# A change to a kernel

A Trainium2 kernel in raw Bass. Each change is traced through the code before it is run; then its result is given, and at the end why.

## The inputs

From the reference program:

~~~python
D_MODEL = 1024
BATCH = 1
SEQ = 256
DEPTH = 1
GRID_W = 64
CTX_LEN = 256
N_HEADS = 4
D_KEY = D_MODEL // 2
D_VAL = D_MODEL
HEAD_K = D_KEY // N_HEADS
HEAD_V = D_VAL // N_HEADS
DECAY_RANK = 16
DECAY_TAU = 16.0
CHUNK = 64
D_CONV = D_MODEL
CONV_W = 3
D_FF = ((-(-8 * D_MODEL // 3)) + 255) // 256 * 256
EPS = 1e-6
IN_SPLITS = (D_KEY, D_KEY, D_VAL, D_VAL, 2 * DECAY_RANK, D_CONV, D_CONV, D_CONV, D_MODEL, D_MODEL)
N_IN = sum(IN_SPLITS)
Q_BLOCK = 128
D_FF_2 = 2816
FFN_RES_WEIGHT = 0.5
ADA_SUBLAYERS = 3
ADA_WIDTH = ADA_SUBLAYERS * 3 * D_MODEL
MLA_HEADS = 8
MLA_Q_RANK = 256
MLA_KV_RANK = 128
MLA_NOPE = 64
MLA_ROPE = 32
MLA_V = 64
ROPE_THETA = 10000.0
CA_HEADS = 8
CA_HEAD_DIM = 64
CA_LEFT_CHUNKS = 8
CA_BAND = CA_LEFT_CHUNKS + 1
MAX_REL_DIST = 256
CA_WIDTH = CA_HEADS * CA_HEAD_DIM
MLA_OUT_WIDTH = MLA_HEADS * MLA_V
W_IN_COLS = MLA_Q_RANK + MLA_KV_RANK + MLA_ROPE + 3 * CA_WIDTH + 2 * D_MODEL
NEG_INF = -1e30
_drawn_inputs = setup_inputs
def setup_inputs(seed=0):
    out = dict(first_inputs(seed))
    for name, value in second_inputs(seed + 1).items():
        if name != "x":
            out[name + "_2"] = value
    return out
def setup_inputs(seed=0):
    import zlib
    import numpy as np
    out = dict(_drawn_inputs(seed))
    spreads = {}
    factors = {'ctx': 2.909,
     'c_ctx': 4.092,
     'b_ada': 4.261,
     'g_mix': 6.292,
     'w_dec_up': 3.168,
     'b_dec': 38.377,
     'g_head': 64.0,
     'g_ffn': 29.118,
     'g_final': 2.794,
     'mla_q_norm_2': 8.0,
     'mla_kv_norm_2': 3.252,
     'rel_bias_2': 4.617,
     'ffn2_norm_2': 3.999}
    for name, (base, spread) in spreads.items():
        noise = np.random.default_rng([zlib.crc32(name.encode()), seed]).standard_normal(out[name].shape)
        drawn = base * np.exp(spread * noise) if base else spread * noise
        out[name] = __import__('jax').numpy.asarray(drawn.astype(out[name].dtype))
    for name, factor in factors.items():
        out[name] = (out[name] * factor).astype(out[name].dtype)
    return out
~~~

## The kernel

This version passes the check below. Parts that the changes do not touch are left out, as marked.

~~~python
import math
from contextlib import ExitStack
import concourse.bass as bass
from concourse import mybir
F32 = mybir.dt.float32
F32R = mybir.dt.float32r
U32 = mybir.dt.uint32
I32 = mybir.dt.int32
ALU = mybir.AluOpType
ACT = mybir.ActivationFunctionType
AX = mybir.AxisListType
P = 128
D = 1024
T = 256
TT = T // P
KD = D // P
EPS = 1e-6
H1, HK, HV = 4, 128, 256
RANK = 16
CH = 64
NC = T // CH
DFF = 2816
NF = DFF // 256
H2 = 8
NOPE, ROPE, VD = 64, 32, 64
HR = ROPE // 2
QH = NOPE + ROPE
NEG = -1e30
# ... lines 29 to 35 stand in the diff
P1 = ([("dd", 0)] + [("k", n) for n in range(2)] + [("v", n) for n in range(4)] + [("q", n) for n in range(2)]
      + [(s, n) for n in range(4) for s in ("cb", "cc", "ch")] + [("g", n) for n in range(4)]
      + [("conv_out", n) for n in range(4)] + [(s, n) for s in ("ga", "gb") for n in range(4)]
      + [("gla_out", n) for n in range(4)] + [("mix_out", n) for n in range(4)])
P2 = ([("ql", 0), ("kl", 0), ("cq", 0), ("cq", 1), ("uq", 0), ("ck", 0), ("ck", 1), ("ukv", 0), ("cv", 0), ("cv", 1)]
      + [(s, n) for s in ("ga2", "gb2") for n in range(4)]
      + [("bra", n) for n in range(2)] + [("brb", n) for n in range(2)] + [("out2", n) for n in range(4)])
N1, N2, NFF = len(P1), len(P2), 3 * NF
BASE_FFN = [N1, N1 + NFF, N1 + 2 * NFF + N2]
BASE_P2 = N1 + 2 * NFF
UNITS = N1 + 3 * NFF + N2
DUAL = ("dd", "k", "v")
U_K, U_V, U_Q, U_CB = (P1.index((s, 0)) for s in ("k", "v", "q", "cb"))
TOKEN_MAJOR = ("v", "g", "mix_out", "ql", "kl", "cv", "out2")
def unit_banks(base, plan):
    banks, held, before = [], {}, []
    for n, (kind, m) in enumerate(plan):
        if n == 0:
            b = [0]
        elif kind in DUAL:
            b = [4, 7] if n % 2 == 0 else [5, 6]
        elif kind in ("uq", "ukv"):
            b = [0, 1, 2, 3]
        elif kind in ("bra", "brb"):
            b = [4, 5] if m % 2 == 0 else [6, 7]
        else:
            b = [4 + n % 2]
        before.append(sorted({held[x] for x in b if x in held}))
        for x in b:
            held[x] = n
        banks.append(b)
    return banks, before
BANKS1, BEFORE1 = unit_banks(0, P1)
BANKS2, BEFORE2 = unit_banks(0, P2)
DVE_EVACS = ("ch", "g", "gla_out", "mix_out", "bra", "brb", "out2")
def evac_counts(plan, start_act, start_dve):
    a, v, out = start_act, start_dve, []
    for kind, _ in plan:
        if kind in DVE_EVACS:
            v += 1
            out.append(("dve", v))
        else:
            a += 1
# ... lines 79 to 100 left out
def ada_pos(n):
    return n if n < NADA1 else n - NADA1 if n < ADA_P2 else n - ADA_P2
GATE_UNITS = [0, 12, 24, 36, 48]
NORM_UNITS = {2: (4, 8), 3: (16, 20), 4: (28, 32), 5: (40, 44)}
# ... lines 105 to 108 left out
BROWS = 48 + 72
ADA2_STEP = [1, 3, 5, 7, 9, 11, 12, 13, 14, 15, 16, 17]
def build(nc, a, out):
    with ExitStack() as ctx:
        def sb(name, shape, dt=F32):
            return ctx.enter_context(nc.sbuf_tensor(name, shape, dt))
        def sem(name):
            return ctx.enter_context(nc.semaphore(name))
        X = sb("X", [P, TT, D])
        raw = [sb(f"raw{i}", [P, KD * UC]) for i in range(RING)]
        whi = [sb(f"whi{i}", [P, KD * UC], F32R) for i in range(RING)]
        wlo = [sb(f"wlo{i}", [P, KD * UC], F32R) for i in range(RING)]
        ada_raw = sb("ada_raw", [P, KD, UC])
# ... lines 122 to 127 left out
        ones = sb("ones", [P, P])
        twin = [ctx.enter_context(nc.psum_tensor(f"twin{i}", [P, 2, 512], F32)) for i in range(4)]
        bank = [twin[i // 2][:, i % 2, :] for i in range(8)]
# ... lines 131 to 140 left out
        ident = at(85, P)
# ... lines 142 to 150 left out
        bcol = cols(BROWS)
        c3 = cols(KD, 3)
        shift = cols(2, KD)
        scale = cols(2, KD)
# ... lines 155 to 164 left out
        alpha = trig.rearrange("p (g h c) -> p g h c", g=8, h=2)
        acc = at(0, 20 * UC)
        GR = at(20, D)
        ada0 = [at3(8 * j, KD, UC) for j in range(8)]
        ctxX = at3(64, TT, D)
        craw = at3(81, 3, KD)
        vrows = at(82, P)
        brows = at(82.5, P)
        dd_out = at(20, P)
        ada_flat = ada_raw[:, :, :].rearrange("p k n -> p (k n)")
        ada_half = ada_flat.rearrange("p (k n) -> p k n", k=4)
        c_wide = ada_flat[:, 0:KD * 32].rearrange("p (k s) -> p k s", k=KD)
        start_rows = [ada_flat[:, 256 + P * q:384 + P * q] for q in range(4)]
        dd_w = ada_flat[:, 768:768 + KD * P].rearrange("p (k w) -> p k w", k=KD)
        v_l = at3(24, TT, D)
        on = v_l
        v_c = at3(32, TT, D)
        sigb = at3(32, KD, T)
        qT1 = at3(40, H1, T)
        kT1 = at3(44, H1, T)
        siga = at3(40, KD, T)
        kTc = at3(48, H1, T)
        Eb = [at(52 + 2 * g, 512) for g in range(4)]
        Lb = [at(60 + 2 * g, 512) for g in range(4)]
        Qb = [at(12 + 2 * g, 512) for g in range(4)]
        k_tokc = [at3(52 + 2 * g, TT, 2, P) for g in range(4)]
        k_tok = [at3(kb, TT, 2, P) for kb in (48, 50, 44, 46)]
        scT = [at3(68 + 2 * x, TT, 2, P) for x in range(2)]
        later_S = [[at(kb, 512) for kb in kbs] for kbs in ((32, 34, 36), (38, 8, 10))]
        Mc, Ml = [at(81, 512), at(68, 512)], [at(83, 512), at(70, 512)]
        Xr = at3(52, TT, D)
        msk64 = at(72, 512)
        ones256 = at(74, 256)
        causal = [at(75, P), at(75.5, P)]
        ghb = at(76, HV)
        wdec = at3(77, 2, 512)
        T0, T1 = at(81, 512), at(83, 512)
        yT = X[:, :, :].rearrange("p t d -> p (t d)").rearrange("p (k t) -> p k t", k=KD)
        Xf = X[:, :, :].rearrange("p t d -> p (t d)")
        cbS = [Xf[:, 0:512], at(77, 512)]
        ccS = [Xf[:, 512:1024], at(79, 512)]
        uS, yS = Xf[:, 1024:1536], Xf[:, 1536:2048]
        finrow = [at(52, D), at(56, D)]
# ... lines 208 to 213 stand in the diff
        aF, bF = at(60, 512), at(62, 512)
        xg = at3(44, TT, D)
        qf = at3(24, TT, H2, QH)
        kf = at3(30, TT, H2, QH)
        vm = at3(36, TT, H2 * VD)
        qlS = at3(40, TT, QR)
        klS = at3(42, TT, KVR + ROPE)
        latF = at3(32, 3, T)
        Pb = [at(40, 512), at(42, 512)]
        qT2 = at3(44, H2, T)
        kT2 = at3(52, H2, T)
        caq = at3(60, 4, T)
        cak = at3(64, 4, T)
        cav = at3(68, TT, 512)
        Ur = at(64, 2048)
        U = at3(72, H2, T)
        st2 = int(80 * KB)
        mx = arena[:, st2:st2 + 8].rearrange("p (a b) -> p a b", a=2)
        sm = arena[:, st2 + 8:st2 + 40].rearrange("p (a b) -> p a b", a=4)
        rin = arena[:, st2 + 40:st2 + 72].rearrange("p (a b) -> p a b", a=4)
        ss2 = arena[:, st2 + 72:st2 + 76]
        rs2 = arena[:, st2 + 76:st2 + 80]
        inv = arena[:, st2 + 80:st2 + 96]
        ang = arena[:, st2 + 96:st2 + 128]
        nrd = arena[:, st2 + 128:st2 + 160]
        posi = arena[:, st2 + 160:st2 + 162]
        posf = arena[:, st2 + 162:st2 + 164]
        siga2 = at3(24, KD, T)
        sigb2 = at3(44, KD, T)
        osb = at3(32, TT, 512)
        osb2 = at3(40, TT, 512)
        pT = [T0, T1]
        rot = [arena[:, (81 * KB) + 256 * n:(81 * KB) + 256 * n + 256].rearrange("p (t h r) -> p t h r", t=TT, h=H2)
               for n in range(4)]
        landed = [sem(f"landed{i}") for i in range(RING)]
        hi_ready = sem("hi_ready")
        lo_ready = sem("lo_ready")
        unit_used = sem("unit_used")
        act_evac = sem("act_evac")
        dve_evac = sem("dve_evac")
        act_chain = sem("act_chain")
        dve_chain = sem("dve_chain")
        pool_chain = sem("pool_chain")
        ada_landed = sem("ada_landed")
        ada_landed_p = sem("ada_landed_p")
        ada_mac = sem("ada_mac")
        start_ada = [sem(f"start_ada{j}") for j in range(8)]
        c_in = sem("c_in")
        c_silu = sem("c_silu")
        vec_in = sem("vec_in")
        x_in = [sem("x_in0"), sem("x_in1")]
        dec_in = sem("dec_in")
        xr_in = sem("xr_in")
        u_in = sem("u_in")
        u_turned = sem("u_turned")
        pos_in = sem("pos_in")
        gr_in = sem("gr_in")
        ident_done = sem("ident_done")
        start_mm = sem("start_mm")
        start_row = sem("start_row")
        start_cols = sem("start_cols")
        c_zero = sem("c_zero")
        start_mod = sem("start_mod")
        consts = sem("consts")
# ... lines 278 to 283 stand in the diff
        x_ready = sem("x_ready")
        sq_done = sem("sq_done")
        rstd_done = sem("rstd_done")
        xn_done = sem("xn_done")
        tr_done = sem("tr_done")
        h_done = sem("h_done")
        h_dve = sem("h_dve")
        hhi_done = sem("hhi_done")
        hlo_done = sem("hlo_done")
        zd_mm = sem("zd_mm")
        z_abs = sem("z_abs")
        z_log = sem("z_log")
        z_min = sem("z_min")
        scan_done = sem("scan_done")
        d_done = sem("d_done")
        ex_done = sem("ex_done")
        eq_done = sem("eq_done")
        ek_done = sem("ek_done")
        ktc_tr = sem("ktc_tr")
        ktc_sb = sem("ktc_sb")
        kt_tr = sem("kt_tr")
        kt_sb = sem("kt_sb")
        s0_mm = sem("s0_mm")
        s0_ready = sem("s0_ready")
        kv_mm = sem("kv_mm")
        v_add = sem("v_add")
        s_scaled = sem("s_scaled")
        qm_done = sem("qm_done")
        sc_mm = sem("sc_mm")
        sc_ready = sem("sc_ready")
        ox_mm = sem("ox_mm")
        tap_done = sem("tap_done")
        osq_done = sem("osq_done")
        orstd_done = sem("orstd_done")
        on_done = sem("on_done")
        sig_done = sem("sig_done")
        v_done = sem("v_done")
        vhi_done = sem("vhi_done")
        vlo_done = sem("vlo_done")
        yb_done = sem("yb_done")
        gt_done = sem("gt_done")
        ont_tr = sem("ont_tr")
        onhi_done = sem("onhi_done")
        onlo_done = sem("onlo_done")
# ... lines 328 to 340 left out
        sqg_piece = sem("sqg_piece")
# ... lines 342 to 401 left out
        def cview(w, c0, n=UC):
            return w.rearrange("(k p) n -> p k n", p=P)[:, :, c0:c0 + n]
        def unit_source(kind, n):
# ... lines 405 to 411 left out
            if kind in first:
                w, c0 = first[kind]
                width = P if kind == "dd" else UC
                return cview(w, c0 + UC * n, width), KD, width
# ... lines 416 to 423 left out
        def ada_source(n):
            if ADA_P2 <= n < ADA_LAST:
                blk, c0 = ADA[n - n % 2]
                k = 4 * (n % 2)
                return a["w_ada_2"][0].rearrange("(p k) n -> p k n", k=KD)[:, k:k + 4, c0:c0 + 2 * UC]
            blk, c0 = ADA[n]
            w = a["w_ada"][0] if blk == 0 else a["w_ada_2"][0]
            return w.rearrange("(p k) n -> p k n", k=KD)[:, :, c0:c0 + UC]
# ... lines 432 to 434 left out
        def _(sp):
# ... lines 436 to 444 left out
            def load_ffn(f):
# ... lines 446 to 457 left out
                def step(i, m):
                    load(u0 + 2, i, w_in[:, :, piece(UC, i, UC, UC)], KD)
                    load(u0 + 3, i, w_in[:, :, piece(UC, i, DFF + UC, UC)], KD)
                    load(u0 + 4, i, w_out[:, piece(2, i, 0, 2), :], 2)
                    if f < 2:
# ... lines 463 to 469 left out
                        sp.dma_start(ada_raw[:], w[:, :, piece(UC, i, c0 - UC * m, UC)]).then_inc(ada_landed, 16)
                    elif m in LAST_STEPS and i == m:
                        load_ada(ADA_LAST + LAST_STEPS.index(m))
                load(u0, 0, w_in[:, :, 0:UC], KD)
                load(u0 + 1, 0, w_in[:, :, DFF:DFF + UC], KD)
# ... lines 475 to 480 left out
            def load_start(j):
                sp.dma_start(ada0[j], a["w_ada"][0].rearrange("(p k) n -> p k n", k=KD)[:, :, UC * j:UC * j + UC])\
# ... lines 483 to 535 left out
        def norm_bank(n, b):
            return {0: (1, 2, 1, 2), 1: (4, 7, 4, 7), 2: (5, 6, 7, 2), 5: (4, 6, 7, 2)}.get(n, (4, 5, 6, 2))[b]
        def column_bank(n):
            return 7 if n in (3, 4) else 3
        def gate_bank(r):
            return {0: 6, 3: 2}.get(r, 4)
# ... lines 542 to 547 left out
        def head_group(n2, half):
            return {6: half, 7: 2 + half, 8: 4 + half, 9: 6 + half}.get(n2)
# ... lines 550 to 572 left out
        def _(pool):
            n_chain = [0]
            def link(ins):
                n_chain[0] += 1
                ins.then_inc(pool_chain, 1)
                pool.wait_ge(pool_chain, n_chain[0])
# ... lines 579 to 611 left out
            def twice_norm():
                for t in range(TT):
# ... lines 614 to 619 left out
                    pool.wait_ge(sqg_piece, 2 * t + 1)
# ... lines 621 to 624 left out
                    pool.wait_ge(sqg_piece, 2 * t + 2)
# ... lines 626 to 640 left out
            link(nc.gpsimd.memset(ident, 0.0))
            nc.gpsimd.affine_select(out=ident, in_=ident, compare_op=ALU.not_equal, fill=1.0, base=0,
                                    pattern=[[-1, P]], channel_multiplier=1).then_inc(ident_done, 1)
            nc.gpsimd.memset(one, 1.0)
            nc.gpsimd.memset(ones[:], 1.0)
# ... lines 646 to 699 left out
        @block.scalar
        def _(act):
            n_chain = [0]
            def link(ins):
                n_chain[0] += 1
                ins.then_inc(act_chain, 1)
                act.wait_ge(act_chain, n_chain[0])
            def run(o, i, f=ACT.Copy, **kw):
                return nc.scalar.activation(o, i, f, **kw)
            def split(u, i=0, count=1):
                if isinstance(i, int) and u + 3 * i >= UNITS:
                    return
                act.wait_ge(landed[ring(u)], landings(u, i))
                if not isinstance(i, int) or u + 3 * i >= RING:
                    act.wait_ge(unit_used, lin(3, i, u - RING + 1))
                run(whi[ring(u)][:], raw[ring(u)][:]).then_inc(hi_ready, count)
            def squares(n):
                for t in range(TT):
                    c = 2 * n + t
                    if n < 2:
                        act.wait_ge(x_in[n], 16)
                        run(wlo[1 + n][:, D * t:D * t + D], (ctxX if n == 0 else X)[:, t, :], ACT.Square,
                            accum_out=ss[:, c:c + 1]).then_inc(sq_done, 1)
                        continue
                    act.wait_ge(x_ready, (0 if n == 2 else 4) + t + 1)
                    run(XN[:, t, D - UC:D], X[:, t, D - UC:D], ACT.Square, scale=float(D) ** -0.5,
                        accum_out=ss[:, c:c + 1]).then_inc(sq_done, 1)
            def partial_squares(n):
                act.wait_ge(x_part, 3 if n == 2 else 6)
                for t in range(TT):
                    ins = run(XN[:, t, 0:D - UC], X[:, t, 0:D - UC], ACT.Square, scale=float(D) ** -0.5,
                              accum_out=ss[:, PARTIAL[n] + t:PARTIAL[n] + t + 1])
                ins.then_inc(part_done, 1)
            def piece_squares(f):
                for t in range(TT):
                    for x in range(2):
                        j, cs = 2 * t + x, slice(512 * x, 512 * x + 512)
                        act.wait_ge(x_piece, 4 * f + j + 1)
                        run(XN[:, t, cs], X[:, t, cs], ACT.Square, scale=float(D) ** -0.5,
                            accum_out=part8[:, j:j + 1]).then_inc(sq_piece, 1)
                        if f == 0:
                            act.wait_ge(xg_piece, j + 1)
                            run(at(32 + 2 * j, 512), xg[:, t, cs], ACT.Square, scale=float(D) ** -0.5,
# ... lines 743 to 748 stand in the diff
                               bias=shift[:, 0, k:k + 1], scale=scale[:, 0, k:k + 1])
                for k in range(KD):
                    if k % 4 < 2:
                        act.wait_ge(tr_done, 4 * n + k // 2 + 1)
                        affine(k, h).then_inc(h_done, 1)
                        act.wait_ge(h_done, h_count(n, k))
                    else:
                        act.wait_ge(h_dve, h_count(n, k))
                    run(hi[:, k, :], h[:, k, :]).then_inc(hhi_done, 1)
            def start_quarter(q):
                h, ks = start_h[1][q], slice(2 * q, 2 * q + 2)
                act.wait_ge(start_mod, q + 1)
                act.wait_ge(tr_done, start_turned(0, q))
                for m in range(2):
                    k = 2 * q + m
                    ins = run(h[:, m, :], bank[norm_bank(0, q)][:, T * m:T * m + T], ACT.Identity,
                              bias=shift[:, 1, k:k + 1], scale=scale[:, 1, k:k + 1])
                ins.then_inc(h_done, 1)
                act.wait_ge(h_done, q + 1)
                run(B_hi[:, ks, :], h).then_inc(hhi_done, 1)
                act.wait_ge(h_dve, q + 1)
                run(A_hi[:, ks, :], start_h[0][q]).then_inc(hhi_done, 1)
            def conv_high(n):
                act.wait_ge(v_done, n + 1)
                run(B_hi[:, 2 * n:2 * n + 2, :], uS.rearrange("p (m t) -> p m t", m=2)).then_inc(vhi_done, 1)
            def evac1(u):
                kind, n = P1[u]
                eng, count = EV1[u]
                b = BANKS1[u]
                act.wait_ge(unit_used, u + 1)
                two = slice(2 * n, 2 * n + 2)
                b3 = [bank[x][:].rearrange("p (m t) -> p m t", m=2) for x in b]
                if kind == "dd":
                    run(dd_out, bank[0][:, 0:P]).then_inc(act_evac, 1)
                elif kind == "k":
                    run(kT1[:, two, :], b3[0])
                    run(kTc[:, two, :], b3[1]).then_inc(act_evac, 1)
                elif kind == "v":
                    run(v_l[:, :, UC * n:UC * n + UC], b3[0])
                    run(v_c[:, :, UC * n:UC * n + UC], b3[1]).then_inc(act_evac, 1)
                elif kind == "q":
                    run(qT1[:, two, :], b3[0], scale=float(HK) ** -0.5).then_inc(act_evac, 1)
                elif kind in ("cb", "cc"):
# ... lines 792 to 809 left out
            def conv_tap(n):
                act.wait_ge(dve_evac, EV1[P1.index(("ch", n))][1])
                for m in range(2):
                    c = VEC["w_conv"] + KD + 2 * n + m
                    ins = run(yS[:, T * m:T * m + T], uS[:, T * m:T * m + T], scale=vec[:, c:c + 1])
# ... lines 815 to 825 left out
            def soft_part(g):
                act.wait_ge(z_abs, 2 * g + 4)
                for v in (Eb[g], Lb[g], Eb[g + 1], Lb[g + 1]):
                    ins = run(v, v, ACT.Exp, scale=-1.0)
# ... lines 830 to 832 left out
            def decays(g):
# ... lines 834 to 837 left out
                run(E[:, :, lo] if d == 0 else E[:, :, hi], R[:, :, hi] if d == 0 else R[:, :, lo], ACT.Exp,
                    scale=1.0 / 16).then_inc(ex_done, 1)
                act.wait_ge(d_done, g + 1)
                run(alpha[:, g], alpha[:, g], ACT.Exp, scale=1.0 / 16)
                run(Qb[g], Ml[g % 2], ACT.Exp, scale=1.0 / 16)
                run(Lb[g], Ml[g % 2], ACT.Exp, scale=-1.0 / 16).then_inc(eq_done, 1)
# ... lines 844 to 849 left out
            def scale_state(g, n):
# ... lines 851 to 854 left out
                for h in range(2):
                    v = S[:, HV * h:HV * h + HV]
                    ins = run(v, v, scale=alpha[:, g, h, c:c + 1])
# ... lines 858 to 920 left out
            def second():
# ... lines 922 to 925 left out
                def evac2(n2):
# ... lines 927 to 942 left out
                    if kind == "cv":
                        run(cav[:, :, UC * n:UC * n + UC], b3).then_inc(act_evac, 1)
# ... lines 945 to 965 left out
                for n2 in range(N2):
# ... lines 967 to 972 left out
                    if n2 == 3:
                        act.wait_ge(lat_tr, 1)
                        for k in range(2):
                            c = VEC["mla_q_norm_2"] + k
                            run(latF[:, k, :], bank[6][:, T * k:T * k + T], scale=vec[:, c:c + 1])
                        act.wait_ge(lat_tr, 2)
                        c = VEC["mla_kv_norm_2"]
                        run(latF[:, 2, :], bank[7][:, 0:T], scale=vec[:, c:c + 1]).then_inc(lat_f, 1)
                        act.wait_ge(lat_f, 1)
                        run(B_hi[:, 0:3, :], latF).then_inc(lat_hi, 1)
                    for half in range(2):
# ... lines 984 to 989 left out
                        if slot is not None and slot < NJ:
# ... lines 991 to 995 left out
                            for x, h in enumerate(heads):
                                v = Pb[j % 2][:, K * x:K * x + K]
                                ins = run(v, v, ACT.Exp, bias=mx[:, j % 2, x:x + 1], scale=-1.0,
# ... lines 999 to 1029 left out
            run(bcol, bank[6][:, P:P + BROWS]).then_inc(vec_done, 1)
# ... lines 1031 to 1066 left out
            piece_squares(2)
            for t in range(TT):
                act.wait_ge(frs_done, 2 + t + 1)
                act.wait_ge(xg_piece, 4 + t + 1)
                run(XN[:, t, 512:D], xg[:, t, 512:D], scale=rstd[:, 14 + t:15 + t]).then_inc(out_act, 1)
        @block.tensor
        def _(pe):
            def mm(o, l, r, start, stop, **kw):
                return nc.tensor.matmul(o, l, r, start=start, stop=stop, **kw)
            def three(o, w, x, stat_w, first, last, **kw):
                (wh, wl), (xh, xl) = w, x
                for j, (p, q) in enumerate(((wh, xh), (wh, xl), (wl, xh))):
                    l, r = (p, q) if stat_w else (q, p)
                    ins = mm(o, l, r, first and j == 0, last and j == 2, **kw)
                return ins
            def step_product(u, o, x, half, token_major, k, start, w0=None, check=True):
                s = ring(u)
                wh = whi[s][:].rearrange("p (k w) -> p k w", k=KD)
                wl = wlo[s][:].rearrange("p (k w) -> p k w", k=KD)
                ms = slice(P * half, P * half + P)
                if token_major:
                    w, xx = (wh[:, k, :], wl[:, k, :]), (x[0][:, k, ms], x[1][:, k, ms])
                else:
                    ws = ms if w0 is None else slice(w0, w0 + P)
                    w, xx = (wh[:, k, ws], wl[:, k, ws]), (x[0][:, k, :], x[1][:, k, :])
                return three(o, w, xx, not token_major, start, k == KD - 1, skip_group_check=not check)
            def product(u, o, x, half, token_major, w0=None):
                for k in range(KD):
                    ins = step_product(u, o, x, half, token_major, k, k == 0, w0)
                return ins
            def first_product(u, o, x, halves, token_major, low, before, w0=None):
                each = 1 if low is hlo_done else 2
                for b in range(KD // each):
                    pe.wait_ge(low, before + b + 1)
                    for half in range(halves):
                        for k in range(each * b, each * b + each):
                            ins = step_product(u, o[:, T * half:T * half + T], x, half, token_major, k,
                                               k == 0 and half == 0, w0, False)
                return ins
            A, B = (A_hi, A_lo), (B_hi, B_lo)
            def keep_warm(b, count):
                for _ in range(count):
                    mm(bank[b][:, 0:P], ones[:], ones[:], True, True)
# ... lines 1110 to 1116 stand in the diff
                        for kk in range(2):
                            k = 2 * b + kk
                            c = T * kk + P * t
                            ins = nc.tensor.transpose(bank[norm_bank(n, b)][:, c:c + P], src[:, t, P * k:P * k + P],
# ... lines 1121 to 1127 stand in the diff
                pe.wait_ge(gr_in, 16 * (r + 1))
                for x in range(2):
                    c = UC * ada_pos(g0) + 512 * x
                    ins = mm(bank[gate_bank(r) + x][:], ones[:], acc[:, c:c + 512], True, True)
# ... lines 1132 to 1143 stand in the diff
                    pe.wait_ge(evac_sem[eng], count)
            def decay_products(g0):
                if g0 == 0:
                    pe.wait_ge(dec_in, 128)
                    pe.wait_ge(consts, 1)
                    pe.wait_ge(act_evac, EV1[0][1])
                else:
                    pe.wait_ge(z_min, 2 * g0)
                for g in (g0, g0 + 1):
                    d, p, order = gla_pass(g)
                    for h in range(2):
                        for i in range(4):
                            r, c = slice(32 * i, 32 * i + 32), HK * (2 * p + h)
                            o = T * (g % 2) + P * h
                            ins = mm(bank[i][:, o:o + P], wdec[r, d, c:c + HK], dd_out[r, :], True, True)
                ins.then_inc(zd_mm, 4)
            def turn_keys(g, src, done):
                src = pair3(src)
                for t in range(TT):
                    for h in range(2):
                        c = P * (2 * t + h)
                        ins = nc.tensor.transpose(bank[g][:, c:c + P], src[:, h, P * t:P * t + P], ident)
                ins.then_inc(done, 1)
            def ctx_state(g):
                d, p, order = gla_pass(g)
                pe.wait_ge(ktc_sb, g + 1)
                if g >= 2:
                    pe.wait_ge(s0_ready, g - 1)
                for h in range(2):
                    c = HV * (2 * p + h)
                    for t in range(TT):
                        ins = mm(bank[6 + g % 2][:, HV * h:HV * h + HV], k_tokc[g][:, t, h, :], v_c[:, t, c:c + HV],
                                 t == 0, t == TT - 1)
                ins.then_inc(s0_mm, 1)
            def chunk_state(g, n):
                d, p, order = gla_pass(g)
                c = order[n]
                t, off = c // 2, CH * (c % 2)
                rows = slice(off, off + CH)
                pe.wait_ge(kt_sb, g + 1)
                if n:
                    pe.wait_ge(v_add, kv_order(g, n - 1))
                elif g < 2:
# ... lines 1187 to 1189 left out
                for h in range(2):
                    v0 = HV * (2 * p + h)
                    ins = mm(bank[6 + g % 2][:, HV * h:HV * h + HV], k_tok[g][rows, t, h, :],
                             v_l[rows, t, v0:v0 + HV], True, True)
                ins.then_inc(kv_mm, 1)
            def scores(g):
# ... lines 1196 to 1199 left out
                for h in range(2):
                    for c in range(NC):
                        for x in range(2):
# ... lines 1203 to 1205 left out
                            ins = mm(bank[6 + g % 2][r0:r0 + CH // 2, c0:c0 + ni], k3[:, h, js:js + CH // 2],
                                     q3[:, h, i0:i0 + ni], True, True)
                ins.then_inc(sc_mm, 1)
            def inside_chunks(g):
                d, p, order = gla_pass(g)
                pe.wait_ge(sc_ready, g + 1)
                for t in range(TT):
                    for h in range(2):
                        c = HV * (2 * p + h)
                        mm(bank[2 * t + p][:, HV * h:HV * h + HV], scT[g % 2][:, t, h, :], v_l[:, t, c:c + HV],
                           d == 0 and h == 0, False, skip_group_check=True)
            def between_chunks(g):
# ... lines 1218 to 1220 left out
                for t in range(TT):
                    for h in range(2):
                        for c in (2 * t, 2 * t + 1):
                            S = state(g, order.index(c))
                            off = CH * (c % 2)
                            ins = mm(bank[2 * t + p][off:off + CH, HV * h:HV * h + HV],
# ... lines 1227 to 1269 left out
            def ffn(f):
                u0, n0 = BASE_FFN[f], NF * f
                def up_step(u, b, half, k):
# ... lines 1273 to 1278 left out
                    if k:
                        mm(o[:, 0:T], wl, A_hi[:, k, :], False, False, skip_group_check=True)
                        return mm(o[:], wh, pair, False, k == KD - 1, skip_group_check=True)
                    mm(o[:], wh, pair, True, False, skip_group_check=True)
                    return mm(o[:, 0:T], wl, A_hi[:, k, :], False, False, skip_group_check=True)
# ... lines 1284 to 1328 left out
            def second():
                def job(slot):
                    if slot < NJ:
# ... lines 1332 to 1335 left out
                        for x, h in enumerate(heads):
# ... lines 1337 to 1341 left out
                            ins = mm(bank[score_bank(slot)][:, K * x:K * x + K], l, r, True, True)
                        ins.then_inc(js_mm, 1)
                    if 2 <= slot < NJ + 2:
# ... lines 1345 to 1348 left out
                        for c in range(4):
                            ins = nc.tensor.transpose(bank[7][:, P * c:P * c + P], Pb[j % 2][:, P * c:P * c + P], ident)
                        ins.then_inc(jt_mm, 1)
                    if 3 <= slot < NJ + 3:
# ... lines 1353 to 1357 left out
                        for x, h in enumerate(heads):
                            for kt in range(t + 1):
                                c = P * (x * (t + 1) + kt)
                                ins = mm(o[:, VD * h:VD * h + VD], pT[j % 2][:, c:c + P], v[:, kt, VD * h:VD * h + VD],
                                         kt == 0, kt == t)
                        ins.then_inc(jo_mm, 1)
                def out_group(kk, m):
# ... lines 1365 to 1371 left out
                    for x in range(2):
                        for t in range(TT):
                            f0 = P * (2 * m + x)
                            ins = nc.tensor.transpose(b[:, T * x + P * t:T * x + P * t + P], o[:, t, f0:f0 + P], ident)
# ... lines 1376 to 1438 left out
            def after_half(n2, half, job, out_group):
                if n2 == 3 and half == 0:
                    pe.wait_ge(lat_n, 1)
                    for k in range(2):
                        for t in range(TT):
                            c = T * k + P * t
                            ins = nc.tensor.transpose(bank[6][:, c:c + P], qlS[:, t, P * k:P * k + P], ident)
                    ins.then_inc(lat_tr, 1)
                    pe.wait_ge(lat_n, 2)
                    for t in range(TT):
                        ins = nc.tensor.transpose(bank[7][:, P * t:P * t + P], klS[:, t, 0:KVR], ident)
                    ins.then_inc(lat_tr, 1)
                g = head_group(n2, half)
                if g is not None:
# ... lines 1453 to 1462 left out
                    for h in range(2):
                        for t in range(TT):
                            c = P * (2 * h + t)
                            ins = nc.tensor.transpose(bank[6 + g % 2][0:QH, c:c + P], src[:, t, 2 * (g % 4) + h, :],
                                                      ident)
# ... lines 1468 to 1476 left out
            def start_modulation(q):
# ... lines 1478 to 1481 left out
                for k in range(KD):
                    for i in range(4):
                        x, m = divmod(i, 2)
                        ins = mm(bank[3][32 * i:32 * i + 32, 0:P], c_wide[:, k, :],
                                 ada0[4 * x + q][:, k, P * m:P * m + P], k == 0, k == KD - 1)
                ins.then_inc(start_mm, 1)
            def turn_rows(q):
                pe.wait_ge(start_row, q + 1)
                nc.tensor.transpose(bank[3][:, T:T + P], start_rows[q], ident).then_inc(start_cols, 1)
            def start_turn(n, *quarters):
                src = norm_source(n)
                for t in range(TT):
                    pe.wait_ge(xn_done, 2 * n + t + 1)
                    for q in quarters:
                        if q >= 2:
                            pe.wait_ge((h_done, h_dve)[n], q - 1)
                        for m in range(2):
                            k = 2 * q + m
                            c = T * m + P * t
                            ins = nc.tensor.transpose(bank[norm_bank(n, q)][:, c:c + P], src[:, t, P * k:P * k + P],
                                                      ident)
                        if t == TT - 1:
                            ins.then_inc(tr_done, 1)
            def decay_quarter(q):
# ... lines 1506 to 1510 left out
                for m in range(2):
                    k = 2 * q + m
                    for i in range(4):
                        x, th = 1 - i // 2, i % 2
                        ins = mm(bank[0][32 * i:32 * i + 32, 0:P], dd_w[:, k, 0:2 * RANK],
# ... lines 1516 to 1535 left out
            nc.tensor.transpose(bank[6][:, 0:NVEC], vrows[0:NVEC, :], ident[0:NVEC, 0:NVEC])
            nc.tensor.transpose(bank[6][:, P:P + BROWS], brows[0:BROWS, :], ident[0:BROWS, 0:BROWS])\
# ... lines 1538 to 1560 left out
            for u, (kind, n) in enumerate(P1):
# ... lines 1562 to 1584 left out
                if kind == "ga":
# ... lines 1586 to 1588 left out
                    for m in range(2):
                        for t in range(TT):
                            c = T * m + P * t
                            f0 = HV * n + P * m
                            ins = nc.tensor.transpose(bank[6 + n % 2][:, c:c + P], on[:, t, f0:f0 + P], ident)
# ... lines 1594 to 1603 left out
        def _(dve):
            n_chain = [0]
            def link(ins):
                n_chain[0] += 1
                ins.then_inc(dve_chain, 1)
                dve.wait_ge(dve_chain, n_chain[0])
            def tt(o, x, y, op):
                return nc.vector.tensor_tensor(o, x, y, op)
            def ts(o, x, s1, s2, op0, op1=ALU.bypass):
                if s2 is None:
                    return nc.vector.tensor_scalar(o, x, s1, None, op0)
                return nc.vector.tensor_scalar(o, x, s1, s2, op0, op1)
            def stt(o, x, sc, y, op0, op1):
                return nc.vector.scalar_tensor_tensor(out=o, in0=x, scalar=sc, in1=y, op0=op0, op1=op1)
            def rest(o, x, hi):
                return tt(o, x, hi.bitcast(F32), ALU.subtract)
            def split(u, i=0, count=1):
                if isinstance(i, int) and u + 3 * i >= UNITS:
                    return
                dve.wait_ge(hi_ready, lin(3, i, u + 1))
                rest(wlo[ring(u)][:], raw[ring(u)][:], whi[ring(u)][:]).then_inc(lo_ready, count)
            def split_part(u, part):
                dve.wait_ge(hi_ready, u + 1)
                cs = slice(0, 3 * UC) if part == 0 else slice(3 * UC, KD * UC)
                ins = rest(wlo[ring(u)][:, cs], raw[ring(u)][:, cs], whi[ring(u)][:, cs])
                if part:
                    ins.then_inc(lo_ready, 1)
            def adapt(n, i, dst, blk):
                s = 0 if blk == 0 else 2
                arrived, count = ada_landing(n)
                dve.wait_ge(arrived, lin(16, i, count))
                for k in range(KD):
                    if k:
                        dve.wait_ge(ada_mac, lin(KD, i, KD * ada_order(n) + k))
                        ins = stt(dst, ada_raw[:, k, :], c3[:, k, s:s + 1], dst, ALU.mult, ALU.add)
                    else:
                        ins = ts(dst, ada_raw[:, k, :], c3[:, k, s:s + 1], None, ALU.mult)
                    ins.then_inc(ada_mac, 1)
            def adapt_half(n):
                m, h = n - n % 2, n % 2
                dst = acc[:, UC * ada_pos(m):UC * ada_pos(m) + 2 * UC]
                dve.wait_ge(*ada_landing(n))
                for k in range(4):
                    c = c3[:, 4 * h + k, 2:3]
                    if h or k:
                        dve.wait_ge(ada_mac, KD * ada_order(n) + 2 * k)
                        ins = stt(dst, ada_half[:, k, :], c, dst, ALU.mult, ALU.add)
                    else:
# ... lines 1652 to 1663 stand in the diff
                dve.wait_ge(gr_mm, r + 1)
                for x in range(2):
                    g = GR[:, 512 * x:512 * x + 512]
                    ins = tt(g, g, bank[gate_bank(r) + x][:], ALU.add)
                ins.then_inc(gr_done, 1)
            def norm(n):
                src, dst = (ctxX if n == 0 else xg if n == 3 else X), norm_source(n)
                for t in range(TT):
                    c = 2 * n + t
                    dve.wait_ge(rstd_done, c + 1)
                    ts(dst[:, t, :], src[:, t, :], rstd[:, c:c + 1], None, ALU.mult).then_inc(xn_done, 1)
            def start_copy(q):
                dve.wait_ge(start_mm, q + 1)
                nc.vector.tensor_copy(start_rows[q], bank[3][:, 0:P]).then_inc(start_row, 1)
            def start_columns(q):
                k = slice(2 * q, 2 * q + 2)
                v = bank[3][:, T:T + P].rearrange("p (x k s) -> p x s k", x=2, k=2)[:, :, 0:2, :]
                both = [P, 2, 2]
                if q:
                    start_copy(q)
                dve.wait_ge(start_cols, q + 1)
                if q == 0:
                    dve.wait_ge(vec_done, 1)
                tt(shift[:, :, k], v[:, 0], bcol[:, 2 * q:2 * q + 2].unsqueeze(1).to_broadcast(both), ALU.add)
                c = KD + 2 * q
                link(tt(scale[:, :, k], v[:, 1], bcol[:, c:c + 2].unsqueeze(1).to_broadcast(both), ALU.add))
                g = VEC["g_mix"] + 2 * q
                stt(scale[:, :, k], scale[:, :, k], 1.0, vec[:, g:g + 2].unsqueeze(1).to_broadcast(both),
                    ALU.add, ALU.mult).then_inc(start_mod, 1)
            def start_quarter(q):
                ks = slice(2 * q, 2 * q + 2)
                start_columns(q)
                dve.wait_ge(start_mod, q + 1)
                dve.wait_ge(tr_done, start_turned(1, q))
                for m in range(2):
                    k = 2 * q + m
                    ins = ts(start_h[0][q][:, m, :], bank[norm_bank(1, q)][:, T * m:T * m + T],
                             scale[:, 0, k:k + 1], shift[:, 0, k:k + 1], ALU.mult, ALU.add)
                ins.then_inc(h_dve, 1)
                for s, (hi, lo) in ((1, (B_hi, B_lo)), (0, (A_hi, A_lo))):
                    dve.wait_ge(hhi_done, 2 * q + (1 if s else 2))
                    rest(lo[:, ks, :], start_h[s][q], hi[:, ks, :]).then_inc(hlo_done, 2)
            def affine(n, k):
                return ts(HF[:, k, :], bank[norm_bank(n, k // 2)][:, k % 2 * T:k % 2 * T + T],
                          scale[:, 0, k:k + 1], shift[:, 0, k:k + 1], ALU.mult, ALU.add)
            def norm_low(n):
                h, (hi, lo) = HF, norm_dest(n)
# ... lines 1711 to 1791 left out
            def residual(u, n, b, count, old):
                T = (T0, T1)[n % 2].rearrange("p (t d) -> p t d", t=TT)
                cs = slice(UC * n, UC * n + UC)
# ... lines 1795 to 1797 left out
                g = GR[:, cs].unsqueeze(1).to_broadcast([P, TT, UC])
# ... lines 1799 to 1803 left out
            def last_residual(u, b, old):
                n = 3
                T3 = T1.rearrange("p (t d) -> p t d", t=TT)
                cs = slice(UC * n, UC * n + UC)
                dve.wait_ge(x_part, 2 if old is Xr else 5)
                for t in range(TT):
# ... lines 1810 to 1813 left out
                    ins = tt(T3[:, t, :], bank[1 if t else b][:, 0:UC], GR[:, cs], ALU.mult)
# ... lines 1815 to 1833 left out
            def sums(g):
# ... lines 1835 to 1906 left out
            def gla_front(u):
                if u == U_K:
                    log_decays(0)
                    sums(0)
                    sums(1)
                if u == U_K + 1:
                    log_decays(2)
                    sums(2)
                    split(U_V + 2)
                    sums(3)
# ... lines 1917 to 1942 left out
            def ffn(f):
# ... lines 1944 to 1959 left out
                def step(i, m):
# ... lines 1961 to 1964 left out
                    if f < 2:
                        n1 = NADA1 + NADAF * f
                        if isinstance(i, int):
                            dst = acc[:, UC * (NADAF * f + i):UC * (NADAF * f + i) + UC]
                        else:
                            dst = acc[:, bass.ds(lin(UC, i, UC * NADAF * f), UC)]
                        adapt(n1, i, dst, ADA[n1 + m][0])
                    elif m in LAST_STEPS and i == m:
                        n1 = ADA_LAST + LAST_STEPS.index(m)
                        adapt(n1, 0, acc[:, UC * ada_pos(n1):UC * ada_pos(n1) + UC], ADA[n1][0])
# ... lines 1975 to 2012 left out
            def bias_col(n):
                blk, c0 = ADA[NORM_UNITS[n][0]]
# ... lines 2015 to 2175 left out
            for u in range(N1):
# ... lines 2177 to 2191 left out
                if u in MOD_STEP:
                    n = MOD_STEP[u]
                    adapt(n, 0, acc[:, UC * ada_pos(n):UC * ada_pos(n) + UC], ADA[n][0])
# ... lines 2195 to 2199 left out
            columns(2, column_bank(2), VEC["g_ffn"], bias_col(2), (0,))
# ... lines 2201 to 2203 left out
            columns(3, column_bank(3), VEC["ffn1_norm_2"], bias_col(3), (0,))
# ... lines 2205 to 2210 left out
            columns(4, column_bank(4), VEC["mix_norm_2"], bias_col(4), (0,))
# ... lines 2212 to 2216 left out
            columns(5, column_bank(5), VEC["ffn2_norm_2"], bias_col(5), (0,))
# ... lines 2218 to 2249 left out
~~~

## The check

Each version is built for the chip and then run in the instruction-level simulator with its race detector on. The run must end, and the outputs must be finite and agree with the reference within bounds. A version can fail by a data race, a semaphore race, a deadlock, NaN or inf, wrong values, a read of memory that it has not written, or a refusal by the build. The simulator fills memory that was never written with NaN and refuses most reads of bytes that still belong to an earlier tile.

## Change 1, to the kernel above

~~~diff
--- before.py
+++ after.py
@@ -29,7 +29,6 @@
 QR, KVR = 256, 128
 UC = 256
 RING = 3
-KW = 32
 Q0, K0, V0, G0, DD0 = 0, 512, 1024, 2048, 3072
 CB0, CC0, CHH0, GA0, GB0 = 3104, 4128, 5152, 6176, 7200
 QL0, KL0, CQ0, CK0, CV0, SA0, SB0 = 0, 256, 416, 928, 1440, 1952, 2976
@@ -208,6 +207,7 @@
         start_h = [[at(8 * q + 2 * s, 512).rearrange("p (k t) -> p k t", k=2) for q in range(4)] for s in range(2)]
         XN = at3(24, TT, D)
         HF = at3(32, KD, T)
+        sum_rows = HF[:, KD - 2:KD, :].rearrange("p k t -> p (k t)")
         sF = at(40, 512)
         hF = at(42, 512)
         yF = [at(44 + 2 * n, 512) for n in range(4)]
@@ -278,6 +278,8 @@
         vec_tr = sem("vec_tr")
         vec_done = sem("vec_done")
         as_mm = sem("as_mm")
+        as_rows = sem("as_rows")
+        as_turn = sem("as_turn")
         as_done = sem("as_done")
         gr_mm = sem("gr_mm")
         gr_done = sem("gr_done")
@@ -743,6 +745,8 @@
                                 accum_out=part8[:, 4 + j:5 + j]).then_inc(sqg_piece, 1)
             def modulate(n):
                 h, (hi, lo) = HF, norm_dest(n)
+                act.wait_ge(as_mm, n - 1)
+                run(sum_rows, bank[column_bank(n)][:]).then_inc(as_rows, 1)
                 act.wait_ge(as_done, n - 1)
                 def affine(k, o):
                     return run(o[:, k, :], bank[norm_bank(n, k // 2)][:, k % 2 * T:k % 2 * T + T], ACT.Identity,
@@ -1110,7 +1114,12 @@
             def norm(n):
                 src = norm_source(n)
                 shift_and_scale(n, column_bank(n))
+                warm = {2: 4, 5: 5}.get(n, 3)
                 for t in range(TT):
+                    if t == 0:
+                        keep_warm(7 if n in (2, 5) else 5, {2: 4, 3: 16}.get(n, 5))
+                    else:
+                        turn_sums(n, column_bank(n))
                     for b in range(4):
                         if b == 0:
                             pe.wait_ge(xn_done, 2 * n + t + 1)
@@ -1121,7 +1130,7 @@
                                                       ident)
                         if t == TT - 1:
                             ins.then_inc(tr_done, 1)
-                keep_warm({2: 4, 5: 5}.get(n, 3), 3)
+                keep_warm(warm, 3)
             def gate(r):
                 g0 = GATE_UNITS[r]
                 pe.wait_ge(*ada_done(g0 + 3))
@@ -1132,12 +1141,15 @@
                 ins.then_inc(gr_mm, 1)
             def shift_and_scale(n, b):
                 pe.wait_ge(*ada_done(NORM_UNITS[n][1] + 3))
-                for x in range(2):
-                    for k in range(KD):
-                        c = UC * ada_pos(NORM_UNITS[n][x]) + P * k
-                        o = KW * (KD * x + k)
-                        ins = mm(bank[b][:, o:o + KW], acc[:, c:c + P], ones[:, 0:KW], True, True)
+                for j in range(4):
+                    c = UC * ada_pos(NORM_UNITS[n][j // 2]) + 512 * (j % 2)
+                    ins = mm(bank[b][32 * j:32 * j + 32, :], ones[:, 0:32], acc[:, c:c + 512], True, True)
                 ins.then_inc(as_mm, 1)
+            def turn_sums(n, b):
+                pe.wait_ge(as_rows, n - 1)
+                for m in range(4):
+                    ins = nc.tensor.transpose(bank[b][:, P * m:P * m + P], sum_rows[:, P * m:P * m + P], ident)
+                ins.then_inc(as_turn, 1)
             def wait_banks(u, before, ev):
                 for v in before:
                     eng, count = ev[v]
@@ -1652,12 +1664,13 @@
                         ins = ts(dst, ada_half[:, k, :], c, None, ALU.mult)
                     ins.then_inc(ada_mac, 2)
             def columns(n, b, gain, bias0, src):
-                dve.wait_ge(as_mm, n - 1)
+                dve.wait_ge(as_turn, n - 1)
                 for s in src:
-                    sums = bank[b][:].rearrange("p (k w) -> p k w", w=KW)[:, :, 0]
-                    sh, sc = sums[:, 0:KD], sums[:, KD:2 * KD]
-                    tt(shift[:, s, :], sh, bcol[:, bias0:bias0 + KD], ALU.add)
-                    link(tt(scale[:, s, :], sc, bcol[:, bias0 + KD:bias0 + 2 * KD], ALU.add))
+                    sums = bank[b][:].rearrange("p (m x g w) -> p x g m w", m=4, x=2, g=2)[:, :, :, :, 0]
+                    def by4(v):
+                        return v.rearrange("p (g m) -> p g m", m=4)
+                    tt(by4(shift[:, s, :]), sums[:, 0], by4(bcol[:, bias0:bias0 + KD]), ALU.add)
+                    link(tt(by4(scale[:, s, :]), sums[:, 1], by4(bcol[:, bias0 + KD:bias0 + 2 * KD]), ALU.add))
                     ins = stt(scale[:, s, :], scale[:, s, :], 1.0, vec[:, gain:gain + KD], ALU.add, ALU.mult)
                 ins.then_inc(as_done, 1)
             def gate_row(r):
~~~

### Trace

Step 1, inventory in diff order.
- `KW` is removed.
- `sum_rows` is a new [128, 512] view over HF rows k = 6, 7.
- Semaphores `as_rows` and `as_turn` are new.
- ACT `modulate(n)` waits for `as_mm`, copies the whole column bank to `sum_rows` and increments `as_rows`.
- PE `norm(n)` adds warm matmuls at t=0 (bank 7 for n = 2, 5, bank 5 for n = 3, 4) and `turn_sums` at t=1. The closing warm call is unchanged in value.
- `shift_and_scale` becomes four matmuls, each writing 32 partitions by 512 columns.
- `turn_sums` makes four fp32 transposes back into the column bank.
- DVE `columns` waits for `as_turn` and reads the bank through a new view.

Step 2, removed name. The printed uses of `KW` were in the old `shift_and_scale` and the old `columns`, and both are rewritten. Some lines are left out, so other uses cannot be excluded, but none is printed.

Step 3, the four matmuls. `mm(bank[b][32 * j:32 * j + 32, :], ones[:, 0:32], acc[:, c:c + 512], True, True)` has 32 stationary columns, K=128 and N=512 fp32, exactly one bank. Output starts are 0, 32, 64 and 96, all legal column tiles. Does a later start flag destroy an earlier row group? The Trainium skill's PSUM page says the flag clears bits, not data, over the bank in the quadrants written. The quadrants are disjoint and nothing accumulates later. Concurrent column tiles may share a bank in disjoint partitions. All 128 partitions are written, so the full copy reads no unwritten byte.

Step 4, source indices. For n=2, units 4 and 8: j=0 reads shift columns 0..511, j=1 shift 512..1023, j=2 scale 0..511, j=3 scale 512..1023. The old loop spanned the same 1024 columns from each base (P*k, k up to 7). The coverage is unchanged.

Step 5, layout after the turn. Row 32j+r of `sum_rows` at column 128m+p holds the sum for kind j//2, feature 512*(j%2)+128m+p. Transpose m puts it at partition p, column 128m+32j+r. The view `"p (m x g w) -> p x g m w"` with m=4, x=2, g=2 gives w=32 and offset 128m+64x+32g.
- First, m=0, x=0, g=0: column 0, shift, k=0.
- Middle, m=2, x=1, g=0: column 320, j=2, scale, k=2.
- Last, m=3, x=1, g=1: column 480, j=3, scale, k=7.
`by4` splits k as 4g+m, which matches. Both operands are [128, 2, 4]. Only one tensor input comes from PSUM, legal on DVE. Values agree.

Step 6, the bank's chain of owners. PE matmuls increment `as_mm` on the last, and matmuls complete in order. ACT waits for n-1 (1 for n=2, 4 for n=5) and copies. PE waits `as_rows` >= n-1 and overwrites. DVE waits `as_turn` >= n-1 and reads. Each semaphore has one printed producer and rises by one per norm. Column banks are 3 for n = 2, 5 and 7 for n = 3, 4. Norm banks are (5,6,7,2), (4,5,6,2), (4,5,6,2) and (4,6,7,2). No norm bank equals its column bank.

Step 7, bytes of `sum_rows`. HF starts at 32 KiB, each k takes 1 KiB, so the view is 38 to 40 KiB. It is outside XN (24 to 32) and xg (44 to 52). Does DVE overwrite it before PE has read it? HF k=6, 7 are written by the DVE `affine` after `columns`, whose `as_turn` wait follows the last transpose. ACT writes only k = 0, 1, 4, 5 of HF and waits `as_done` first. That write-after-read is closed by `dve.wait_ge(as_turn, n - 1)`.

Step 8, earlier tenants of 38 to 40 KiB. These include ada0[4], v_c, sigb, a later_S state and vm. The new write comes sooner than the old HF writes, since it no longer needs `as_done` or `tr_done`. The square helpers wait first: `squares` on `x_ready`, `piece_squares` on `x_piece`. If they precede `modulate`, as the statistics need, the mixer's readers of sigb and vm are done. The calling lines are left out. For n=3, ACT itself wrote scratch at `at(32 + 2 * j, 512)`; j=3 covers exactly 38 to 40 KiB. Both writers are on the strictly FIFO ACT queue and the scratch is never visibly read, only its accumulator output. Whether the detector would object depends partly on waits in unseen lines; the order of writes is the intended one.

Step 9, new warm matmuls before `xn_done`. These can meet readers that the old order excluded.
- n=2, bank 7: gate 0 used banks 6 and 7. `mix_out` 2 reuses the bank of `mix_out` 0 and waits for its evacuation, which multiplies by GR. GR is complete only after DVE `gate_row(0)` has read bank 7. Closed.
- n=5, bank 7: bra/brb m=1 used 6 and 7, but out2 consumes their results, and out2 uses only banks 4 and 5 (index 25 takes bank 5). Gate 3 uses 2 and 3. Closed as far as printed.
- n=3 and 4, bank 5: gates 1 and 2 used banks 4 and 5. A gate issued just before the norm would leave DVE reading bank 5. The FFN's gate placement and output banks are left out, so this cannot be closed here. No printed line shows the collision.
The warm results are then overwritten by the transposes when the bank is a norm bank: 7 for n=2 and n=5, 5 for n = 3, 4. The transposes at t=0 follow the warm matmuls on the same engine, so they do not damage data.

Step 10, progress. PE at t=1 waits for `as_rows`, which needs only ACT and `as_mm`, issued before. It reaches t=1 after `xn_done` >= 2n+1. DVE `columns` now depends on that. Does `columns(n)` precede the DVE `norm(n)`? If it did, DVE would wait for `as_turn`, PE for `xn_done`, a cycle. The lines around `columns(2, ...)` are left out. ACT has no cycle: its copy precedes its `as_done` wait, and the statistics must precede it already, because the affines need normalised rows turned by PE. The last transposes of t=1 come after `turn_sums`, and DVE needs them only later through `tr_done`.

Step 11, operands of the turn. `sum_rows` is fp32 SBUF [128, 128] slices, `ident` is fp32 [128, 128], and the output is fp32 PSUM at 512-byte steps. ACT reads PSUM and writes SBUF, both allowed. Full fp32 sums pass through a copy and a transpose, with no narrowing visible.

Step 12, weighing. The index algebra, the PSUM chain and the SBUF reuse agree. The riskiest new access is ACT's early write of HF rows 6 and 7 together with DVE's later overwrite, closed by the `as_turn` wait. Two points rest on unseen lines: the DVE order of `norm` and `columns` (a deadlock if reversed), and bank 5's readers before n = 3, 4 (a race). No printed line makes either happen, so the forecast is a pass with some reserve.

Verdict before the run: it passes the check (chance of passing: 73 in 100).

### Result

The version failed with a data race.

~~~text
PsumBankConflict: PSUM bank conflict (core 0): PE WRITE(twin2) and the earlier DVE READ(twin2) both use PSUM bank 5, partitions 0-31, and nothing orders them: the earlier instruction is DVE instruction #553 and engine PE is only synchronized with DVE instructions through #551.
Prior Instruction I-9763 : DVE TensorTensor out=[dt.float32@arena_set+5632:[[22272, 128], [1, 512]]] in=[dt.float32@arena_set+5632:[[22272, 128], [1, 512]], dt.float32@twin2_set+512:[[1024, 128], [1, 512]]] op=AluOpType.add  update:S[gr_done]++1
Current Instruction I-5771 :  PE Matmult out=[dt.float32@twin2_set+512:[[1024, 128], [1, 128]]] in=[dt.float32@ones_set:[[128, 128], [1, 128]], dt.float32@ones_set:[[128, 128], [1, 128]]] start_tensor_calc=True stop_tensor_calc=True tile_size=(128, 128) tile_position=(0, 0) 
~~~

## Why change 1 failed

Another version passed the same check. Against the failing version:

~~~diff
--- before.py
+++ after.py
@@ -746,6 +746,8 @@
             def modulate(n):
                 h, (hi, lo) = HF, norm_dest(n)
                 act.wait_ge(as_mm, n - 1)
+                if n == 3:
+                    act.wait_ge(sqg_piece, 4)
                 run(sum_rows, bank[column_bank(n)][:]).then_inc(as_rows, 1)
                 act.wait_ge(as_done, n - 1)
                 def affine(k, o):
@@ -1117,7 +1119,7 @@
                 warm = {2: 4, 5: 5}.get(n, 3)
                 for t in range(TT):
                     if t == 0:
-                        keep_warm(7 if n in (2, 5) else 5, {2: 4, 3: 16}.get(n, 5))
+                        keep_warm(7 if n in (2, 5) else 6, {2: 4, 3: 16}.get(n, 5))
                     else:
                         turn_sums(n, column_bank(n))
                     for b in range(4):
~~~

The reported pair is DVE's second add in `gate_row`, `ins = tt(g, g, bank[gate_bank(r) + x][:], ALU.add)` with x=1, and a warm matmul. The output offset 5632 is GR's base 20·256 = 5120 plus 512. `gate_bank(r)` is 4 for r = 1, 2, 4, so x=1 reads bank 5, which is `twin2` +512.

At t=0 the change puts `keep_warm(7 if n in (2, 5) else 5, ...)` before `pe.wait_ge(xn_done, 2 * n + t + 1)`. PE has seen DVE only through #551, while the read is #553. Norm 3 after gate 1 is likely; the message names neither.

In the passing kernel the norm's first write to bank 5 was the b=1 transpose, after `xn_done`. DVE presumably raises that later in its queue than the gate adds; the calling lines are left out, but the pass of that version fits it. Hunk 2 moves the warm writes to bank 6, which no gate 1 or 2 add reads. That removes the conflict rather than hiding it.

The deciding rule, in the message and on the PSUM page, is that two engines on one bank and quadrant must be ordered. A chip would be harmed where they overlap: that page gives `PSUM_COLLISION` and wrong reads. The matmul could also overwrite gate sums before they reach GR. No chip run shows it.

The trace in hindsight. Step 9 named the right place, "A gate issued just before the norm would leave DVE reading bank 5", then let it go with "No printed line shows the collision". That reversed the burden: an ordering was needed. `shift_and_scale` waits only for `ada_done`, the new call has no wait of its own, and the first printed wait covering the gate adds is `xn_done`, which comes afterwards. Nothing printed in `norm` makes PE wait for `gr_done`. Step 12 then ranked HF rows 6 and 7 as the riskiest access and forecast a pass. Step 9 also says that out2 uses only banks 4 and 5, but `last_residual` reads `bank[1 if t else b]`, so a last unit also uses bank 1; that slip does not touch this fault.

Step 8 left a second place half open: for n=3 the copy into `sum_rows` follows the j=3 scratch write at 38 to 40 KiB, ordered only by ACT's queue. The other version adds a wait on `sqg_piece` there. Whether the checker would have objected without it is not run. The deadlock named in step 10 did not occur in the passing version, which keeps the same turn.

To carry over. When filler matmuls are moved ahead of a wait, list the last reader or writer of their PSUM bank on every other engine, gate rows included, and require a wait that PE has already passed. If the only covering wait comes after the filler, count it as a race.
